# A change to a kernel

A Trainium2 kernel in raw Bass. Each change is traced through the code before it is run; then its result is given, and at the end why.

## The inputs

From the reference program:

~~~python
D_MODEL = 1024
BATCH = 1
SEQ = 256
DEPTH = 2
CHUNK = 64
N_A = DEPTH // 2
N_B = DEPTH - N_A
RET_HEADS = 4
RET_DK = D_MODEL // RET_HEADS
RET_DV = 2 * RET_DK
RET_V = RET_HEADS * RET_DV
MLA_HEADS = 8
QK_NOPE = 128
QK_ROPE = 64
V_HEAD = 128
Q_LORA = 256
KV_LORA = 128
Q_BLOCK = 128
N_EXPERTS = 16
N_GROUPS = 4
EXPERTS_PER_GROUP = N_EXPERTS // N_GROUPS
TOP_K = 2
D_EXPERT = 512
ROPE_THETA = 10000.0
EPS = 1e-6
kernel_name = "yoco_retention_mla_grouped_moe"
_drawn_inputs = setup_inputs
def setup_inputs(seed: int = 0) -> dict:
    key = jax.random.key(seed)
    ks = jax.random.split(key, 32)
    f32 = jnp.float32
    D = D_MODEL
    def nrm(k, shape, fan_in, mult=1.0):
        return jax.random.normal(k, shape, f32) * (mult * fan_in ** -0.5)
    def gain(k, shape):
        return 1.0 + 0.02 * jax.random.normal(k, shape, f32)
    offset = jax.random.randint(ks[2], (BATCH, 1), 0, 4096, dtype=jnp.int32)
    positions = offset + jnp.arange(SEQ, dtype=jnp.int32)[None, :]
    return {
        "x": jax.random.normal(ks[0], (BATCH, SEQ, D), f32),
        "c": jax.random.normal(ks[1], (BATCH, D), f32),
        "positions": positions,
        "w_mod": nrm(ks[3], (DEPTH, D, 6 * D), D, 0.5),
        "b_mod": 0.02 * jax.random.normal(ks[4], (DEPTH, 6 * D), f32),
        "norm_mix": gain(ks[5], (DEPTH, D)),
        "norm_ffn": gain(ks[6], (DEPTH, D)),
        "ret_w_in": nrm(ks[7], (N_A, D, 2 * D + 2 * RET_V), D),
        "ret_w_out": nrm(ks[8], (N_A, RET_V, D), RET_V),
        "w_mod_kv": nrm(ks[9], (D, 2 * D), D, 0.5),
        "b_mod_kv": 0.02 * jax.random.normal(ks[10], (2 * D,), f32),
        "norm_kv": gain(ks[11], (D,)),
        "mla_w_kv_a": nrm(ks[12], (D, KV_LORA + QK_ROPE), D),
        "mla_kv_norm": gain(ks[13], (KV_LORA,)),
        "mla_w_kv_b": nrm(ks[14], (KV_LORA, MLA_HEADS * (QK_NOPE + V_HEAD)), KV_LORA),
        "mla_w_q_a": nrm(ks[15], (N_B, D, Q_LORA), D),
        "mla_q_norm": gain(ks[16], (N_B, Q_LORA)),
        "mla_w_q_b": nrm(ks[17], (N_B, Q_LORA, MLA_HEADS * (QK_NOPE + QK_ROPE)), Q_LORA),
        "mla_w_o": nrm(ks[18], (N_B, MLA_HEADS * V_HEAD, D), MLA_HEADS * V_HEAD),
        "router_w": nrm(ks[19], (D, N_EXPERTS), D),
        "router_b": 0.01 * jax.random.normal(ks[20], (N_EXPERTS,), f32),
        "moe_w_gate": nrm(ks[21], (DEPTH, N_EXPERTS, D, D_EXPERT), D),
        "moe_w_up": nrm(ks[22], (DEPTH, N_EXPERTS, D, D_EXPERT), D),
        "moe_w_down": nrm(ks[23], (DEPTH, N_EXPERTS, D_EXPERT, D), D_EXPERT),
        "final_norm": gain(ks[24], (D,)),
    }
def setup_inputs(seed=0):
    import zlib
    import numpy as np
    out = dict(_drawn_inputs(seed))
    spreads = {}
    factors = {'b_mod_kv': 4.69,
     'norm_kv': 8.0,
     'mla_kv_norm': 8.0,
     'mla_q_norm': 8.0,
     'final_norm': 2.86}
    for name, (base, spread) in spreads.items():
        noise = np.random.default_rng([zlib.crc32(name.encode()), seed]).standard_normal(out[name].shape)
        drawn = base * np.exp(spread * noise) if base else spread * noise
        out[name] = __import__('jax').numpy.asarray(drawn.astype(out[name].dtype))
    for name, factor in factors.items():
        out[name] = (out[name] * factor).astype(out[name].dtype)
    return out
~~~

## The kernel

This version passes the check below. Parts that the changes do not touch are left out, as marked.

~~~python
from contextlib import ExitStack
import numpy as np
import concourse.bass as bass
from concourse import mybir
F32 = mybir.dt.float32
I32 = mybir.dt.int32
ALU = mybir.AluOpType
ACT = mybir.ActivationFunctionType
AX = mybir.AxisListType
P = 128
D = 1024
KT = D // P
# ... lines 13 to 16 left out
MH, NOPE, ROPE, VH = 8, 128, 64, 128
HALF = ROPE // 2
QL, KVL = 256, 128
# ... lines 20 to 41 left out
def constants():
    c = np.zeros((P, C_ALL), np.float32)
    i = np.arange(P)
    c[:, C_IDENT:C_IDENT + P] = np.eye(P)
    c[:, C_TRI:C_TRI + P] = i[:, None] < i[None, :]
    c[:, C_ONES:C_ONES + P] = 1
    c[:, C_SLOT:C_SLOT + SLOTS] = np.arange(SLOTS) + 1
    c[:, C_OVER:C_OVER + ROUNDS - 1] = SLOTS * np.arange(1, ROUNDS) + 0.5
    c[:, C_TOKEN:C_TOKEN + TT] = 2 * (i[:, None] + P * np.arange(TT)) - NO_ROW
    c[:, C_BACK:C_BACK + 2 * TT] = (2 * (i[:, None, None] + P * np.arange(TT)[:, None]) + np.arange(2)).reshape(P, -1) - NO_ROW
    for e in range(NE):
        c[e::32, C_SUM4 + e] = 1
    c[:, C_ROW + P - 1] = 1
    j = np.arange(EG)
    c[:, C_EARLIER:C_EARLIER + EG * EG] = np.where(j[None, :] < j[:, None], -np.finfo(np.float32).tiny, 0).reshape(-1)
    c[:, C_FREQ] = 10000.0 ** (-i / P)
    c[:, C_FREQ + 1] = np.tile(10000.0 ** (-i[:HALF] / HALF), P // HALF)
    n = np.arange(SEQ)
    for h in range(RH):
        g = np.log1p(-(2.0 ** (-5.0 - h)))
# ... lines 62 to 75 stand in the diff
        FOLDED[(_v, _half)] = len(FOLDED) + 1
MOD_STORED = {}
for _v, _w in enumerate(MODV):
    for _half in range(2 if _w in GATES or 2 * _v < FIRST_MOD else 0):
        MOD_STORED[(_v, _half)] = len(MOD_STORED) + 1
FOLDED_ALL = [max(n for (w, _), n in FOLDED.items() if w == v) for v in range(len(MODV))]
N_ROWS, N_LATE = 15, 5
# ... lines 83 to 89 stand in the diff
    ROUND_MODS.append(list(range(_m, _m + MODS_PER_ROUND[_r])))
    _m += len(ROUND_MODS[-1])
    if _r >= EARLY:
        STREAM.append(("win", _r))
    if _r > EARLY:
        STREAM += [("mod", m) for m in ROUND_MODS[-1]]
    elif _r == EARLY:
        STREAM += [("mod", m) for m in range(FIRST_MOD, _m)]
assert _m == LATE_MOD
STREAM += [("wout", i) for i in range(4)]
N_RET = len(STREAM)
# ... lines 101 to 108 stand in the diff
def build_kernel(nc, t, out):
    with ExitStack() as ctx:
        def sb(name, shape, dt=F32):
            return ctx.enter_context(nc.sbuf_tensor(name, shape, dt))
        def sem(name):
            return ctx.enter_context(nc.semaphore(name))
        ring = sb("ring", [P, RING, 4096])
        h = sb("h", [P, TT, D])
        y = sb("y", [P, TT, D])
        xnT = sb("xnT", [P, KT, SEQ])
        acc = sb("acc", [P, TT, D])
        gate = sb("gate", [P, 4, D])
        part = sb("part", [P, 2, D])
        cst = sb("cst", [P, C_ALL])
        rows, late = acc[0:N_ROWS, 0, :], acc[0:N_LATE, 1, :]
        gains = sb("gains", [3, P])
        cols = sb("cols", [P, KT, N_ROWS])
        cols_n = sb("cols_n", [P, KT, N_ROWS])
        gcol = sb("gcol", [P, KT, N_LATE])
# ... lines 128 to 139 left out
        turned = sb("turned", [P, len(ROW_PAIRS), 2, KT])
# ... lines 141 to 229 left out
        bank = [ctx.enter_context(nc.psum_tensor(f"bank{i}", [P, 512], F32)) for i in range(8)]
        mla_bank = bank[4:] + bank[:4]
        att_bank = [mla_bank[7], mla_bank[0], mla_bank[5]]
# ... lines 233 to 256 left out
        scales_ready, rows_copied, vecs_turned, vecs_ready, vecs_in, ffn_added = (
            sem(n) for n in ("scales_ready", "rows_copied", "vecs_turned", "vecs_ready", "vecs_in", "ffn_added"))
        mod_step, mod_sum, mod_folded, mod_stored = (
            sem(n) for n in ("mod_step", "mod_sum", "mod_folded", "mod_stored"))
# ... lines 261 to 266 left out
        h_turned, ht_act, ht_dve, prep_ready, fixed_done, fixed_copied = (
            sem(n) for n in ("h_turned", "ht_act", "ht_dve", "prep_ready", "fixed_done", "fixed_copied"))
# ... lines 269 to 289 left out
        S = {n: sem(n) for n in MOE}
# ... lines 291 to 301 left out
        def _(sp):
            def source(kind, n):
                if kind == "mod":
                    m, b = MODV[n // 2]
# ... lines 306 to 315 left out
                if kind == "kva":
                    return t["mla_w_kv_a"].rearrange("(p k) n -> p k n", p=P)
                if kind == "qa":
                    return t["mla_w_q_a"][0].rearrange("(p k) n -> p k n", p=P)
                if kind == "kvb":
                    return t["mla_w_kv_b"].rearrange("(k p) n -> p k n", p=P)
                if kind == "qb":
# ... lines 323 to 344 left out
            def released(i):
                kind, n = STREAM[i] if i < N_RET else MLA_ITEMS[i - MLA_AT]
                s, v = {"mod": (mod_sum, n + 1), "win": (win_done, 2 * n + 2), "wout": (wo_used, n + 1),
                        "kva": (kr_raw, 1), "qa": (qa_raw, 1), "kvb": (kv_done, 8), "qb": (qb_done, 6),
                        "wo0": (wo_used, 4), "wo1": (mix_done, 8)}[kind]
# ... lines 350 to 358 left out
            first("mod", 0)
            first("mod", 1)
            first("win", 0, (0,))
            first("win", 1, (0,))
            first("mod", 2)
            released(0)
            first("mod", 3)
            first("win", 2, (0,))
            for r in range(EARLY):
                first("win", r, (1,))
            for i in range(AT[("win", EARLY)], N_RET):
                kind, n = STREAM[i]
                released(i - RING)
                load(i, source(kind, n))
            for l in range(2):
                base = MOE_AT[l]
                def ahead(j):
                    released(base - RING + j)
                    load(base + j, matrix(l, 0, j))
                last = matrix(l, 0, 5)
                def outside_down():
                    if l == 0:
                        sp.wait_ge(o_done, 2 * RH)
                    else:
# ... lines 383 to 394 stand in the diff
                sp.wait_ge(h_ready, 4 * l + 4)
                sp.dma_start(down1[1], last[:, 1]).then_inc(spare_in[1], 16)
                sp.wait_ge(bounds_ready, l + 1)
                def reload(i, pair, begun):
                    for f in range(2):
                        sp.wait_ge((S["gate_half"], S["gate_done"])[f], begun)
                        for j in range(2):
                            load(i + j, matrix(l, pair, j), (f,))
                    for j in range(2, 4):
                        freed(j, begun)
                        load(i + j, matrix(l, pair, j))
                    freed(4, begun)
                    for f in range(2):
                        for j in range(4, 6):
                            load(i + j, matrix(l, pair, j), (f,))
                def freed(j, begun):
                    if j == 0:
# ... lines 412 to 453 left out
                if l == 0:
                    total = sp.value_load(bounds[l][0:1, PAIRS:PAIRS + 1], min_val=PAIRS, max_val=ROUNDS * PAIRS * (l + 1))
                    for j, (kind, n) in enumerate(MLA_ITEMS):
# ... lines 457 to 466 left out
        def _(pe):
# ... lines 468 to 498 left out
            def mod_parts_of(m):
                i = AT[("mod", m)]
# ... lines 501 to 513 left out
            def gate_sum(v, n, b=None):
                if b is None and (v > FIRST_MOD // 2 or n):
                    pe.wait_ge(mod_stored, MOD_STORED[(v, n)] - 1)
                b = bank[5] if b is None else b
                pe.matmul(b[:], ones, part[:, v % 2, n * 512:(n + 1) * 512], start=True, stop=True).then_inc(mod_folded, 1)
            def row_sum(v, b):
                pe.wait_ge(mod_sum, 2 * v + 2)
                at = C_ROW + P - 1 - ROW_OF[v][1]
                for g in range(2):
                    ins = pe.matmul(b[32 * g:32 * g + 32, :], cst[:, at:at + 32], part[:, v % 2, g * 512:(g + 1) * 512],
                                    start=(ROW_OF[v][1] == 0), stop=(ROW_OF[v][1] == 1))
                ins.then_inc(mod_folded, 1)
            def mod_gather(m):
                v, half = divmod(m, 2)
                if half == 0:
                    if MODV[v - 1] in GATES and 2 * (v - 1) >= FIRST_MOD:
                        gate_sum(v - 1, 1)
                    return
                if MODV[v] in GATES:
                    pe.wait_ge(mod_sum, m + 1)
                    gate_sum(v, 0)
                    return
                g, r = ROW_OF[v]
                if g and r == 0:
                    pe.wait_ge(rows_copied, g)
                row_sum(v, bank[4])
            def turn_ffn(g, b):
                pe.wait_ge(rows_copied, g + 1)
# ... lines 542 to 596 left out
            for r in range(EARLY, 12):
# ... lines 598 to 637 left out
                if r == 9:
                    pe.wait_ge(mod_stored, MOD_STORED[(5, 1)])
# ... lines 640 to 656 left out
                        ins = pe.matmul(bank[2 * tt + n][:], yT(4 * i + kk)[:, tok(tt)], w[:, kk, n * 512:(n + 1) * 512],
                                        start=(i == 0 and kk == 0), stop=(i == 3 and kk == 3))
                    if i == 3:
                        ins.then_inc(mix_done, 1)
                return ins
            pe.wait_ge(yT_copied, 6)
            wout(0, 0)
            wout(1, 0)
            turn_head(3, 0)
            pe.wait_ge(o_norm, 8)
            wout(0, 1).then_inc(wo_used, 1)
            turn_head(3, 1)
            wout(1, 1).then_inc(wo_used, 1)
            wout(2, 0)
            wout(2, 1).then_inc(wo_used, 1)
            pe.wait_ge(yT_copied, 8)
            wout(3, 0)
            wout(3, 1)
            def fixed_logits(l, b):
                pe.wait_ge(prep_ready, l + 1)
                pe.wait_ge(rows_copied, 3 + l)
                pe.matmul(b[:, 0:NE], ones, shifted[:], start=True, stop=True).then_inc(fixed_done, 1)
            fixed_logits(0, bank[4])
            def experts(l):
                n = 1 + 2 * l
                begin0 = pe.value_load(bounds[0][0:1, PAIRS:PAIRS + 1], min_val=PAIRS, max_val=ROUNDS * PAIRS) if l else 0
                def turn_h(tt, f):
                    for j in range(4):
                        k = 4 * f + j
                        at = bank[(5, 6, 7, 4)[2 * tt + f]][:, j * P:(j + 1) * P]
                        if tt == 1 and f == 1 and j >= 2:
                            at = bank[6][:, (j - 2) * P:(j - 1) * P]
                        ins = pe.transpose(at, h[:, tt, k * P:(k + 1) * P], ident)
                    ins.then_inc(h_turned, 1)
                def logits_of(tt, f):
                    for k in range(4 * f, 4 * f + 4):
                        g = 32 * (k % 4)
                        ins = pe.matmul(bank[5][g:g + 32, tok(tt)], wrm[:, k, :], xnT[:, k, tok(tt)], start=(f == 0), stop=(f == 1))
                    return ins
                pe.wait_ge(fixed_copied, l + 1)
                pe.wait_ge(h_ready, 4 * l + 2)
# ... lines 698 to 720 left out
                else:
                    pe.wait_ge(mod_sum, N_MOD)
                    gate_sum(13, 0, bank[1])
                    gate_sum(13, 1, bank[2])
# ... lines 725 to 737 left out
                def rounds(pair, begin, end, here, w, last=False):
                    chosen_slots = pick_last if last else pick
                    with pe.Fori(begin, end) as u:
# ... lines 741 to 797 left out
                        if l:
                            pe.wait_ge(mod_stored, MOD_STORED[(13, 1)])
# ... lines 800 to 866 left out
            kva = item("kva", 0)[:, 0:KT * 192].rearrange("p (k n) -> p k n", k=KT)
            pe.wait_ge(xn_dve, 8)
            pe.wait_ge(xn_act, 8)
            for tt in range(TT):
                for k in range(KT):
                    ins = pe.matmul(mla_bank[4][:, tt * KVL:(tt + 1) * KVL], hnT[:, k, tok(tt)], kva[:, k, 0:KVL],
                                    start=(k == 0), stop=(k == KT - 1))
            ins.then_inc(ck_raw, 1)
            for f in range(2):
                pe.wait_ge(rope_w, f + 1)
                for k in range(KT):
                    ins = pe.matmul(mla_bank[5][:, f * SEQ:(f + 1) * SEQ], kr_w[:, f, k, :], hnT[:, k, :],
                                    start=(k == 0), stop=(k == KT - 1))
            ins.then_inc(kr_raw, 1)
            qa = item("qa", 0)[:, 0:KT * QL].rearrange("p (k n) -> p k n", k=KT)
            pe.wait_ge(xn_dve, 12)
            pe.wait_ge(xn_act, 12)
            for tt in range(TT):
                for k in range(KT):
                    ins = pe.matmul(mla_bank[6][:, tt * QL:(tt + 1) * QL], xnT[:, k, tok(tt)], qa[:, k, :],
                                    start=(k == 0), stop=(k == KT - 1))
# ... lines 888 to 895 stand in the diff
            ins.then_inc(lat_turned, 1)
            pe.wait_ge(lat_norm, 4)
            for j in range(2):
                for tt in range(TT):
                    ins = pe.transpose(mla_bank[0][:, (2 * j + tt) * P:(2 * j + tt + 1) * P], qn[:, tt, j * P:(j + 1) * P], ident)
            ins.then_inc(lat_turned, 1)
            kvb = item("kvb", 0)[:, 0:2048].rearrange("p (h n) -> p h n", h=MH)
# ... lines 903 to 909 stand in the diff
            pe.wait_ge(kr_mult, 2)
            pe.wait_ge(qaT_ready, 2)
            for tt in range(TT):
                for n in range(2):
                    b = (5, 6, 7, 0)[2 * tt + n]
                    ins = pe.matmul(mla_bank[b][:], ckT[:, tok(tt)], kvb[:, 4 * n:4 * n + 4, NOPE:NOPE + VH], start=True, stop=True)
                    ins.then_inc(kv_done, 1)
            qb = item("qb", 0)[:, 0:2 * 1536].rearrange("p (k h n) -> p k h n", k=2, h=MH)
            pe.wait_ge(kv_act, 4)
            pe.wait_ge(kv_dve, 4)
            for f in range(2):
                pe.wait_ge(rope_w, 3 + f)
                for g in range(2):
                    for k in range(2):
                        ins = pe.matmul(mla_bank[5 + f][:, g * SEQ:(g + 1) * SEQ],
                                        qr_w[:, f, k, g * P:(g + 1) * P],
                                        qaT[:, k, :], start=(k == 0), stop=(k == 1))
                ins.then_inc(qb_done, 1)
            for b in range(4):
# ... lines 929 to 932 left out
                for j in range(2):
                    for k in range(2):
                        ins = pe.matmul(mla_bank[1 + b][:, j * SEQ:(j + 1) * SEQ], qb[:, k, 2 * b + j, 0:NOPE], qaT[:, k, :],
# ... lines 936 to 949 left out
            def turn_probs(hd):
                b = mla_bank[1 + hd % 2]
# ... lines 952 to 957 left out
            def attend(hd):
                b = mla_bank[3 + hd % 2]
# ... lines 960 to 974 left out
                if hd + 2 < MH:
                    scores(hd + 2)
                turn_probs(hd)
                if hd:
                    attend(hd - 1)
            attend(MH - 1)
            pe.wait_ge(att_exp, 2 * MH)
            pe.wait_ge(oT_ready, MH)
            for i in range(2):
                w = item(f"wo{i}", 0).rearrange("p (k n) -> p k n", k=4)
                for tt in range(TT):
                    for n in range(2):
                        for kk in range(4):
                            ins = pe.matmul(mla_bank[(5, 7, 0, 4)[2 * tt + n]][:], oT[:, 4 * i + kk, tok(tt)],
                                            w[:, kk, n * 512:(n + 1) * 512],
                                            start=(i == 0 and kk == 0), stop=(i == 1 and kk == 3))
                        if i == 1:
# ... lines 992 to 1001 stand in the diff
                            fixed_logits(1, mla_bank[3])
            experts(1)
        @block.scalar
        def _(act):
            A = act.activation
            act.dma_start(cst[:, 0:C_DECAY], t["constants"][:, 0:C_DECAY]).then_inc(cst_in, 16)
            act.dma_start(rows[13:15, :], t["norm_mix"]).then_inc(small_in, 16)
            act.dma_start(posi, t["positions"].to_broadcast([P, SEQ])).then_inc(pos_in, 16)
            act.dma_start(late[0:2, :], t["b_mod_kv"].rearrange("(r c) -> r c", c=D)).then_inc(gains_in, 16)
            act.dma_start(late[2:4, :], t["norm_ffn"]).then_inc(gains_in, 16)
            act.dma_start(late[4:5, :], t["norm_kv"].unsqueeze(0)).then_inc(gains_in, 16)
            act.dma_start(gains[0:1, :], t["mla_kv_norm"].rearrange("(r c) -> r c", c=P)).then_inc(gains_in, 16)
            act.dma_start(gains[1:3, :], t["mla_q_norm"].rearrange("l (r c) -> (l r) c", c=P)).then_inc(gains_in, 16)
            def late_loads():
                act.dma_start(cst[:, C_DECAY:C_ALL], t["constants"][:, C_DECAY:C_ALL]).then_inc(decay_in, 16)
                act.wait_ge(wr_cleared, 1)
                act.dma_start(wr[:, :, 0:NE], t["router_w"].rearrange("(k p) n -> p k n", p=P)).then_inc(router_in, 16)
# ... lines 1019 to 1044 left out
            A(cpad[:, :, 0], cols[:, :, 0], ACT.Silu).then_inc(c_silu, 1)
# ... lines 1046 to 1051 left out
            def copy_rows(g, b):
                act.wait_ge(mod_folded, FOLDED_ALL[ROW_PAIRS[g][1]])
                if g == 2:
                    act.wait_ge(vecs_in, 64)
                    act.wait_ge(vecs_turned, 1)
                A(row_tile[g], b[0:64, :], ACT.Copy).then_inc(rows_copied, 1)
                act.wait_ge(rows_copied, g + 1)
                if g:
                    act.wait_ge(vecs_in, 32 * g)
                for r in range(2):
                    act.dma_start(turned[:, g, r, :], row_tile[g][r:64:32, :].rearrange("g (p k) -> g p k", k=KT)).then_inc(vecs_in, 16)
            def modulate_half(f):
                act.wait_ge(scales_ready, f + 1)
                act.wait_ge(mod_stored, 2 * f + 2)
# ... lines 1066 to 1078 left out
            for r in range(12):
                hd = (r - 4) // 2
                if r >= 4 and r % 2 == 0:
                    for tt in range(TT):
                        act.wait_ge(win_done, 2 * r + tt + 1)
                        if hd >= 2:
                            act.wait_ge(o_done, 2 * (hd - 1))
                        A(vh[:, hd % 2, tt, :], bank[tt][:], ACT.Copy).then_inc(v_copied, 1)
                    if hd:
                        copy_head(hd - 1, 0)
                if r >= 4 and r % 2 == 1:
                    for tt in range(TT):
                        act.wait_ge(win_done, 2 * r + tt + 1)
                        if hd:
                            act.wait_ge(yh_ready, 2 * hd)
                        A(sg[:, tt, :].rearrange("p (k j) -> p j k", k=4), bank[2 + tt][:].rearrange("p (j k) -> p j k", k=4),
                          ACT.Silu).then_inc(g_silu, 1)
                if r >= 4 and r % 2 == 0 and hd:
                    copy_head(hd - 1, 1)
# ... lines 1098 to 1108 stand in the diff
                    act.wait_ge(rt_sq, 3 * l + sq)
                    A(root[:, tt:tt + 1], msq[:, sq - 1:sq], ACT.Sqrt, bias=bias, scale=1.0 / D).then_inc(rt_root, 1)
                def copy_turned(b, q):
                    act.wait_ge(h_turned, 4 * l + q + 1)
                    A(xnT[:, 4 * (q % 2):4 * (q % 2) + 4, tok(q // 2)], bank[b][:].rearrange("p (k s) -> p k s", k=4), ACT.Copy).then_inc(ht_act, 1)
                act.wait_ge(h_ready, 4 * l + 2)
                A(y[:, 0, :], h[:, 0, :], ACT.Square, accum_out=msq[:, 0:1]).then_inc(rt_sq, 1)
                root_of(0, 1, eps[:])
                act.wait_ge(fixed_done, l + 1)
                A(fixed[:], bank[(4, 7)[l]][:, 0:NE], ACT.Copy).then_inc(fixed_copied, 1)
                act.wait_ge(h_ready, 4 * l + 3)
                A(y[:, 1, 0:512], h[:, 1, 0:512], ACT.Square, accum_out=msq[:, 1:2]).then_inc(rt_sq, 1)
                copy_turned(5, 0)
                copy_turned(6, 1)
                act.wait_ge(h_ready, 4 * l + 4)
                A(y[:, 1, 512:1024], h[:, 1, 512:1024], ACT.Square, accum_out=msq[:, 2:3]).then_inc(rt_sq, 1)
                act.wait_ge(rstd_ready, 3 * l + 2)
# ... lines 1126 to 1131 left out
                def round_of(u, last):
                    act.wait_ge(S["gathered"], u * 2 + 2)
                    for j in range(4):
                        k = 4 + j
                        ins = A(xgT[:, k, :], bank[5][:, tok(j)], ACT.Identity,
                                bias=modc[:, MOD_COL[l] + 24 + k:MOD_COL[l] + 25 + k],
# ... lines 1138 to 1161 left out
            modulate(2, hnT, 4, MOD_COL[2])
            modulate(2, xnT, 2, MOD_COL[1])
            for tt in range(TT):
                act.wait_ge(ck_raw, 1)
                A(cn[:, tt, :], mla_bank[4][:, tt * KVL:(tt + 1) * KVL], ACT.Square, accum_out=msq[:, tt:tt + 1]).then_inc(lat_sq, 1)
            for tt in range(TT):
                act.wait_ge(qa_raw, 1)
                A(qn[:, tt, :], mla_bank[6][:, tt * QL:(tt + 1) * QL], ACT.Square, accum_out=msq[:, 2 + tt:3 + tt]).then_inc(lat_sq, 1)
# ... lines 1170 to 1172 left out
            A(ckT, mla_bank[7][:, 0:SEQ], ACT.Copy, scale=lat_gain[:, 0:1]).then_inc(ckT_ready, 1)
            for b in (1, 3):
                act.wait_ge(kv_done, b)
                A(knT[:, 2 * (b - 1):2 * b, :], mla_bank[b][:].rearrange("p (k s) -> p k s", k=2), ACT.Copy).then_inc(kv_act, 1)
            for b in (0, 2):
                act.wait_ge(kv_done, 4 + b + 1)
                A(vm[:, b // 2, 0:512], mla_bank[5 + b][:], ACT.Copy).then_inc(kv_act, 1)
            for b in (1, 3):
                act.wait_ge(qb_done, 2 + b)
                A(qnT[:, 2 * (b - 1):2 * b, :], mla_bank[b][:].rearrange("p (k s) -> p k s", k=2), ACT.Copy).then_inc(qb_act, 1)
# ... lines 1183 to 1187 left out
                for tt in range(TT):
                    s = slice(0, P) if tt == 0 else slice(P, P + SEQ)
                    A(prob[:, hd % 2, s], b[:, s], ACT.Exp, bias=smax[:, hd % 3, tt:tt + 1], scale=SOFT,
                      accum_out=ssum[:, hd % 2, tt:tt + 1]).then_inc(att_exp, 1)
            def head_turned(hd):
                act.wait_ge(prob_turned, hd + 1)
                if hd >= 2:
                    act.wait_ge(att_o, hd - 1)
                A(probT[:, hd % 2, :], mla_bank[1 + hd % 2][:, 0:384], ACT.Copy).then_inc(probT_ready, 1)
            def head_out(hd):
                act.wait_ge(att_o, hd + 1)
                A(oT[:, hd, :], mla_bank[3 + hd % 2][:, 0:SEQ], ACT.Copy).then_inc(oT_ready, 1)
            head_exp(0)
            for hd in range(MH):
                if hd + 1 < MH:
                    head_exp(hd + 1)
                head_turned(hd)
# ... lines 1205 to 1211 stand in the diff
        def _(dve):
            own = Count(dstep)
            def inverse_rms(n, tt):
                one = slice(tt, tt + 1)
                dve.wait_ge(squares, n + tt + 1)
                dve.tensor_scalar(var[:, one], msq[:, one], 1.0 / D, EPS, ALU.mult, ALU.add).then_inc(meansq, 1)
                dve.wait_ge(roots, n + tt + 1)
                own.step(dve, dve.reciprocal(rstd[:, one], root[:, one]))
            def normed(n):
                for tt in range(TT):
                    inverse_rms(n, tt)
                    o, a = y[:, tt, :], h[:, tt, :]
                    if n:
                        o, a = o.rearrange("p (k j) -> p j k", k=KT), a.rearrange("p (j k) -> p j k", k=KT)
                    dve.tensor_scalar(o, a, rstd[:, tt:tt + 1], None, ALU.mult).then_inc(y_ready, 1)
            def modulate(n, dst, which, shift):
                for b in (0, 2):
# ... lines 1229 to 1237 left out
            dve.tensor_copy(cols[:].rearrange("p k v -> p (k v)"), bank[4][:, 0:KT * N_ROWS]).then_inc(cols_copied, 1)
# ... lines 1239 to 1245 left out
            dve.tensor_copy(gcol[:].rearrange("p k v -> p (k v)"), bank[5][:, 0:KT * N_LATE]).then_inc(gcol_copied, 1)
# ... lines 1247 to 1249 left out
            def scales(which, scol, gain):
                scale_steps.step(dve, dve.scalar_tensor_tensor(scale[:, which, :], modc[:, scol:scol + 8], 1.0,
                                                               gain, ALU.add, ALU.mult))
            def first_store(m):
# ... lines 1254 to 1256 left out
                dve.tensor_tensor(modc[:, KT * b + 4 * v:KT * b + 4 * v + 4], bank[(6, 6, 4, 5)[m]][:, 4 * f:4 * f + 4],
                                  cols_n[:, 4 * v:4 * v + 4, 1 + b], ALU.add).then_inc(mod_stored, 1)
            def first_scales(f):
                k = slice(4 * f, 4 * f + 4)
                dve.wait_ge(mod_stored, 2 * f + 1)
                scale_steps.step(dve, dve.scalar_tensor_tensor(scale[:, 0, k], modc[:, KT + 4 * f:KT + 4 * f + 4], 1.0,
                                                               cols_n[:, k, 13], ALU.add, ALU.mult))
            def modulate_half(f):
                dve.wait_ge(mod_stored, 2 * f + 2)
# ... lines 1266 to 1294 left out
            def mod_main(m, ks=(0, 1, 2, 3)):
                v, half = divmod(m, 2)
                i = AT[("mod", m)]
                w = slot(i).rearrange("p (k n) -> p k n", k=4)
                o = part[:, v % 2, :]
                if ks[0] == 0:
                    for f in range(2):
                        dve.wait_ge(landed[f][i % RING], 16 * (i // RING + 1))
                    if half == 0:
                        dve.wait_ge(mod_folded, FOLDED_ALL[v - 2])
                for k in ks:
                    c = cpad[:, 4 * half + k, 0:1]
                    if half == 0 and k == 0:
                        ins = dve.tensor_scalar(o, w[:, k, :], c, None, ALU.mult)
                    else:
                        ins = dve.scalar_tensor_tensor(o, w[:, k, :], c, o, ALU.mult, ALU.add)
                    if half == 0 or k < 3:
                        steps.step(dve, ins)
                if ks[-1] < 3:
                    return
                if half == 0:
                    dve.sem_inc(mod_sum, 1)
                else:
                    ins.then_inc(mod_sum, 1)
            def gate_store(v, n, b=None):
                dve.wait_ge(mod_folded, FOLDED[(v, n)])
                dve.wait_ge(gb_in, 16 * 4)
                o = gate[:, GATES[MODV[v]], n * 512:(n + 1) * 512]
                b = bank[5] if b is None else b
                dve.tensor_tensor(o, b[:], o, ALU.add).then_inc(mod_stored, 1)
            def vectors(g, bias):
                c = (MOD_COL[0] + 3 * KT, MOD_COL[2], MOD_COL[1], MOD_COL[1] + 3 * KT)[g]
                dve.wait_ge(vecs_in, 32 * (g + 1))
                dve.tensor_tensor(modc[:, c:c + 16].rearrange("p (r k) -> p r k", r=2), turned[:, g], bias.rearrange("p k v -> p v k"),
                                  ALU.add).then_inc(vecs_ready, 1)
                dve.wait_ge(vecs_ready, g + 1)
# ... lines 1331 to 1341 left out
            def mod_store(m):
                v, half = divmod(m, 2)
                if half == 0:
                    if MODV[v - 1] in GATES:
                        gate_store(v - 1, 1)
                elif MODV[v] in GATES:
                    gate_store(v, 0)
            for m in (2, 3):
                i = AT[("mod", m)]
# ... lines 1351 to 1366 left out
            for r in range(12):
                hd = (r - 4) // 2
                for m in ROUND_MODS[r]:
                    mod_main(m)
# ... lines 1371 to 1395 left out
                    dve.tensor_scalar(var[:, 0:2], mv[:, :, 1], EPS, None, ALU.add).then_inc(o_var, 1)
                    dve.wait_ge(o_root, hd + 1)
                    own.step(dve, dve.reciprocal(rstd[:, 0:2], root[:, 0:2]))
                    if hd:
                        dve.wait_ge(yh_turned, 2 * hd)
                    for tt in range(TT):
                        dve.tensor_scalar(on[:, tt, :].rearrange("p (k j) -> p j k", k=4), bank[2 + tt][:].rearrange("p (j k) -> p j k", k=4),
                                          mv[:, tt, 0:1], rstd[:, tt:tt + 1], ALU.subtract, ALU.mult).then_inc(o_norm, 1)
                    for tt in range(TT):
                        dve.wait_ge(o_norm, 2 * hd + tt + 1)
                        dve.wait_ge(g_silu, 2 * hd + tt + 1)
                        dve.tensor_tensor(on[:, tt, :], on[:, tt, :], sg[:, tt, :], ALU.mult).then_inc(yh_ready, 1)
            vectors(0, cols[:, :, 4:6])
            scales(1, MOD_COL[0] + 32, gcol[:, :, 2])
            ffn_vectors(0, bank[5])
            router_prep(0)
            vectors(1, gcol[:, :, 0:2])
# ... lines 1413 to 1418 stand in the diff
                    s = slice(n * 512, (n + 1) * 512)
                    dve.wait_ge(mix_done, 4 * l + i + 1)
                    dve.tensor_tensor(acc[:, tt, s], bank[banks[i]][:], gate[:, 2 * l, s], ALU.mult).then_inc(h_prod, 1)
                for i in range(3):
                    weighted(i)
                dve.wait_ge(rt_root, 2 * l + 1)
                dve.reciprocal(rstd[:, 0:1], root[:, 0:1]).then_inc(rstd_ready, 1)
                dve.wait_ge(rt_sq, 3 * l + 2)
                dve.tensor_scalar(msq[:, 3:4], msq[:, 1:2], 1.0 / D, EPS, ALU.mult, ALU.add).then_inc(rstd_ready, 1)
                weighted(3)
                dve.wait_ge(h_prod, 4 * l + 4)
                s = slice(512, 1024)
                dve.tensor_tensor(h[:, 1, s], h[:, 1, s], acc[:, 1, s], ALU.add).then_inc(h_ready, 1)
            def experts(l):
                n = 1 + 2 * l
                dve.wait_ge(h_turned, 4 * l + 3)
                dve.tensor_copy(xnT[:, 0:4, tok(1)], bank[7][:].rearrange("p (k s) -> p k s", k=4)).then_inc(ht_dve, 1)
# ... lines 1436 to 1504 left out
                if l:
                    gate_store(13, 0, bank[1])
                    gate_store(13, 1, bank[2])
# ... lines 1508 to 1517 left out
                def round_of(u, last):
                    dve.wait_ge(S["gathered"], u * 2 + 1)
                    for k in range(4):
                        ins = dve.tensor_scalar(xgT[:, k, :], bank[4][:, tok(k)], scale[:, 1 + 2 * l, k:k + 1],
                                                modc[:, MOD_COL[l] + 24 + k:MOD_COL[l] + 25 + k], ALU.mult, ALU.add)
# ... lines 1523 to 1535 left out
                    for n2 in range(2):
                        s = slice(n2 * 512, (n2 + 1) * 512)
                        dve.wait_ge(S["down_done"], u * 2 + n2 + 1)
                        dve.scalar_tensor_tensor(yg[:, s], bank[6 + n2][:], info[:, 1:2], gate[:, 2 * l + 1, s],
                                                 ALU.mult, ALU.mult).then_inc(S["yg_ready"], 1)
                    if last:
                        dve.wait_ge(back_in, 32 * (l + 1))
                        into_h(u)
                def bound(i, least):
                    return dve.value_load(bounds[l][0:1, i:i + 1], min_val=least, max_val=ROUNDS * PAIRS * (l + 1))
                with dve.Fori(bound(0, 0) if l else 0, bound(PAIRS - 1, PAIRS - 1)) as u:
                    round_of(u, False)
                with dve.Fori(bound(PAIRS - 1, PAIRS - 1), bound(PAIRS, PAIRS)) as u:
                    round_of(u, True)
                if l == 0:
                    own.step(dve, dve.tensor_copy(boundf[:, 0:1], boundf[:, PAIRS:PAIRS + 1]))
            mixed(0, (0, 1, 2, 3))
            experts(0)
# ... lines 1554 to 1561 stand in the diff
                dve.tensor_tensor(mprod[:, i, :].rearrange("p (f s) -> p f s", f=2),
                                  mla_bank[5][:].rearrange("p (f s) -> p f s", f=2), w, ALU.mult).then_inc(kr_mult, 1)
            dve.wait_ge(lat_sq, 4)
            dve.tensor_scalar(var[:, 0:2], msq[:, 0:2], 1.0 / KVL, EPS, ALU.mult, ALU.add).then_inc(lat_ms, 1)
            dve.tensor_scalar(var[:, 2:4], msq[:, 2:4], 1.0 / QL, EPS, ALU.mult, ALU.add).then_inc(lat_ms, 1)
            dve.wait_ge(lat_root, 1)
            own.step(dve, dve.reciprocal(rstd[:, 0:4], root[:, 0:4]))
            for tt in range(TT):
                dve.tensor_scalar(cn[:, tt, :], mla_bank[4][:, tt * KVL:(tt + 1) * KVL], rstd[:, tt:tt + 1], None, ALU.mult).then_inc(lat_norm, 1)
            for tt in range(TT):
                dve.tensor_scalar(qn[:, tt, :], mla_bank[6][:, tt * QL:(tt + 1) * QL], rstd[:, 2 + tt:3 + tt], None, ALU.mult).then_inc(lat_norm, 1)
# ... lines 1573 to 1588 stand in the diff
                for i in range(2):
# ... lines 1590 to 1596 stand in the diff
            def head_max(hd):
                b = att_bank[hd % 3]
                m = smax[:, hd % 3, :]
                dve.wait_ge(att_score, hd + 1)
                if hd >= 3:
                    dve.wait_ge(att_exp, 2 * (hd - 2))
                for s in (slice(CH, P), slice(P + 3 * CH, P + 4 * CH)):
                    dve.tensor_scalar(b[0:CH, s], b[0:CH, s], -3e38, None, ALU.add).then_inc(att_masked, 1)
                for tt, s in enumerate((slice(0, P), slice(P, P + SEQ))):
                    dve.wait_ge(att_masked, 2 * hd + tt + 1)
                    dve.tensor_reduce(m[:, tt:tt + 1], b[:, s], AX.X, ALU.max).then_inc(att_top, 1)
                dve.wait_ge(att_top, 2 * hd + 2)
                dve.tensor_scalar(m, m, -SOFT, None, ALU.mult).then_inc(att_max, 1)
            def head_scale(hd):
                dve.wait_ge(att_exp, 2 * (hd + 1))
                own.step(dve, dve.reciprocal(srec[:, hd % 2, :], ssum[:, hd % 2, :]))
                for tt, s in enumerate((slice(0, P), slice(P, P + SEQ))):
                    dve.tensor_scalar(prob[:, hd % 2, s], prob[:, hd % 2, s], srec[:, hd % 2, tt:tt + 1], None,
                                      ALU.mult).then_inc(att_prob, 1)
            head_max(0)
            head_max(1)
            for hd in range(MH):
# ... lines 1619 to 1629 stand in the diff
            experts(1)
            dve.wait_ge(fn_in, 16)
            for tt in range(TT):
                inverse_rms(4, tt)
                dve.scalar_tensor_tensor(acc[:, tt, :], h[:, tt, :], rstd[:, tt:tt + 1], gate[:, 0, :],
                                         ALU.mult, ALU.mult).then_inc(h_ready, 1)
        @block.gpsimd
        def _(pool):
            pool.memset(cpad[:].rearrange("p k n -> p (k n)"), 0.0).then_inc(cpad_cleared, 1)
            pool.memset(wr[:].rearrange("p k n -> p (k n)"), 0.0).then_inc(wr_cleared, 1)
            for n in range(8):
                pool.wait_ge(rope_mult, n + 1)
                r, b = n // 2, n % 2
                dst = (qT, kT)[r % 2]
                k = 4 * (r // 2) + 2 * b
                pool.tensor_tensor(dst[:, k, :], prod[:, 0, 0:SEQ], prod[:, 1, SEQ:2 * SEQ], ALU.subtract)
                pool.tensor_tensor(dst[:, k + 1, :], prod[:, 1, 0:SEQ], prod[:, 0, SEQ:2 * SEQ], ALU.add).then_inc(rope_done, 1)
# ... lines 1647 to 1747 left out
            kva = slot(MLA_AT)[:, 0:KT * 192].rearrange("p (k n) -> p k n", k=KT)
            for f in range(2):
                pool.wait_ge(landed[f][MLA_AT % RING], 16 * (MLA_AT // RING + 1))
            for f in range(2):
                src = kva[:, :, KVL + f * HALF:KVL + (f + 1) * HALF]
                pool.tensor_copy(kr_w[:, f].rearrange("p k (c n) -> p k c n", c=4),
                                 src.unsqueeze(2).to_broadcast([P, KT, 4, HALF])).then_inc(rope_w, 1)
            qb = slot(MLA_AT + 3)[:, 0:3072].rearrange("p (k h n) -> p k h n", k=2, h=MH)
            for f in range(2):
                pool.wait_ge(landed[f][(MLA_AT + 3) % RING], 16 * ((MLA_AT + 3) // RING + 1))
            for f in range(2):
                pool.tensor_copy(qr_w[:, f].rearrange("p k (h n) -> p k h n", h=MH),
                                 qb[:, :, :, NOPE + f * HALF:NOPE + (f + 1) * HALF]).then_inc(rope_w, 1)
# ... lines 1761 to 1789 left out
~~~

## The check

Each version is built for the chip and then run in the instruction-level simulator with its race detector on. The run must end, and the outputs must be finite and agree with the reference within bounds. A version can fail by a data race, a semaphore race, a deadlock, NaN or inf, wrong values, a read of memory that it has not written, or a refusal by the build. The simulator fills memory that was never written with NaN and refuses most reads of bytes that still belong to an earlier tile.

## Change 1, to the kernel above

~~~diff
--- before.py
+++ after.py
@@ -62,14 +62,14 @@
         d = n[None, :] - i[:, None]
         c[:, C_DECAY + h * SEQ:C_DECAY + (h + 1) * SEQ] = np.where(d >= 0, np.exp(g * np.maximum(d, 0)), 0) * RDK ** -0.5
     return c
-MODV = [(0, 0), (0, 1), (0, 2), (0, 3), (0, 4), (0, 5), (2, 0), (2, 1)] + [(1, i) for i in range(6)]
+MODV = [(0, 0), (0, 1), (0, 2), (0, 3), (0, 4), (0, 5), (2, 0), (2, 1)] + [(1, i) for i in (0, 1, 3, 4, 2, 5)]
 FIRST_MOD = 4
 N_MOD = 2 * len(MODV)
 MOD_COL = {0: 0, 1: 48, 2: 96}
 GATES = {(0, 2): 0, (0, 5): 1, (1, 2): 2, (1, 5): 3}
-ROW_PAIRS = [(3, 4), (6, 7), (8, 9), (11, 12)]
+ROW_PAIRS = [(3, 4), (6, 7), (8, 9), (10, 11)]
 ROW_OF = {v: (g, r) for g, pair in enumerate(ROW_PAIRS) for r, v in enumerate(pair)}
-LATE_MOD = 20
+LATE_MOD = 24
 FOLDED = {}
 for _v, _w in enumerate(MODV):
     for _half in range(2 if _w in GATES or 2 * _v < FIRST_MOD else 1):
@@ -83,7 +83,7 @@
 WIN = [0, 2, 1, 3] + [b for h in range(RH) for b in (4 + h, 8 + h)]
 EARLY = 3
 STREAM = [("mod", 0), ("mod", 1), ("win", 0), ("win", 1), ("win", 2), ("mod", 2), ("mod", 3)]
-MODS_PER_ROUND = (0, 0, 0, 1, 2, 2, 2, 2, 2, 2, 2, 1)
+MODS_PER_ROUND = (0, 0, 0, 2, 3, 2, 3, 2, 3, 2, 3, 0)
 ROUND_MODS = []
 _m = FIRST_MOD
 for _r in range(12):
@@ -101,8 +101,7 @@
 OUTSIDE = 4
 ARENA = 11520
 MLA_AT = N_RET + 6 * PAIRS - OUTSIDE
-MLA_ITEMS = [("kva", 0), ("qa", 0), ("kvb", 0), ("qb", 0)] + [("mod", m) for m in range(LATE_MOD, LATE_MOD + 6)]
-MLA_ITEMS += [("wo0", 0), ("wo1", 0)] + [("mod", m) for m in range(LATE_MOD + 6, N_MOD)]
+MLA_ITEMS = [("kva", 0), ("qa", 0), ("kvb", 0), ("qb", 0)] + [("mod", m) for m in range(LATE_MOD, N_MOD)] + [("wo0", 0), ("wo1", 0)]
 MOE_AT = [N_RET, MLA_AT + len(MLA_ITEMS)]
 AT = {item: i for i, item in enumerate(STREAM)}
 AT.update({item: MLA_AT + i for i, item in enumerate(MLA_ITEMS)})
@@ -383,12 +382,9 @@
                         sp.wait_ge(att_o, MH)
                     sp.dma_start(down0.rearrange("p (a k) n -> p a k n", a=2), matrix(l, 0, 4)).then_inc(spare_in[0], 16)
                     sp.dma_start(down1[0], last[:, 0]).then_inc(spare_in[1], 16)
-                if l:
-                    outside_down()
                 for j in range(4):
                     ahead(j)
-                if l == 0:
-                    outside_down()
+                outside_down()
                 for j in range(2):
                     released(base - 2 + j)
                     load(base + 4 + j, matrix(l, 1, j))
@@ -888,8 +884,8 @@
             ins.then_inc(qa_raw, 1)
             pe.wait_ge(mod_sum, LATE_MOD + 2)
             pe.wait_ge(kr_mult, 2)
-            gate_sum(10, 0, mla_bank[5])
-            gate_sum(10, 1, mla_bank[3])
+            gate_sum(12, 0, mla_bank[5])
+            gate_sum(12, 1, mla_bank[3])
             pe.wait_ge(lat_norm, 2)
             for tt in range(TT):
                 ins = pe.transpose(mla_bank[7][:, tok(tt)], cn[:, tt, :], ident)
@@ -903,7 +899,7 @@
             pe.wait_ge(ckT_ready, 1)
             for b in range(4):
                 if b == 2:
-                    pe.wait_ge(mod_stored, MOD_STORED[(10, 1)])
+                    pe.wait_ge(mod_stored, MOD_STORED[(12, 1)])
                 for j in range(2):
                     ins = pe.matmul(mla_bank[1 + b][:, j * SEQ:(j + 1) * SEQ], kvb[:, 2 * b + j, 0:NOPE], ckT, start=True, stop=True)
                 ins.then_inc(kv_done, 1)
@@ -992,10 +988,6 @@
                             ins.then_inc(mix_done, 1)
                         elif tt == 1 and n == 1:
                             ins.then_inc(wo_used, 1)
-                        if (i, tt, n) == (0, 0, 0):
-                            row_sum(11, mla_bank[6])
-                        if (i, tt, n) == (0, 1, 1):
-                            row_sum(12, mla_bank[6])
                         if (i, tt, n) == (1, 0, 0):
                             turn_ffn(3, mla_bank[2])
                         if (i, tt, n) == (1, 1, 0):
@@ -1098,11 +1090,11 @@
                 if r >= 4 and r % 2 == 1:
                     act.wait_ge(o_var, hd + 1)
                     A(root[:, 0:2], var[:, 0:2], ACT.Sqrt).then_inc(o_root, 1)
-                if r in (7, 9):
-                    copy_rows(0 if r == 7 else 1, bank[4])
+                if r in (5, 7, 9):
+                    copy_rows((r - 5) // 2, bank[4])
             copy_head(3, 0)
             copy_head(3, 1)
-            copy_rows(2, bank[4])
+            copy_rows(3, bank[4])
             def experts(l):
                 n = 1 + 2 * l
                 def root_of(tt, sq, bias):
@@ -1205,7 +1197,6 @@
                 if hd:
                     head_out(hd - 1)
             head_out(MH - 1)
-            copy_rows(3, mla_bank[6])
             experts(1)
             squares_of(4)
         @block.vector
@@ -1413,6 +1404,8 @@
             scales(4, MOD_COL[2] + 8, gcol[:, :, 4])
             vectors(2, cols[:, :, 7:9])
             scales(2, MOD_COL[1] + 8, cols[:, :, 14])
+            vectors(3, cols[:, :, 10:12])
+            scales(3, MOD_COL[1] + 32, gcol[:, :, 3])
             def mixed(l, banks):
                 def weighted(i):
                     tt, n = i // 2, i % 2
@@ -1554,8 +1547,8 @@
             normed(2)
             modulate(2, hnT, 4, MOD_COL[2])
             modulate(2, xnT, 2, MOD_COL[1])
-            mod_main(20)
-            mod_main(21)
+            mod_main(24)
+            mod_main(25)
             dve.wait_ge(kr_raw, 1)
             for i in range(2):
                 w = trig[:, 1, i:i + 1, :].to_broadcast([P, 2, SEQ])
@@ -1573,16 +1566,16 @@
             dve.wait_ge(lat_turned, 2)
             for j in range(2):
                 dve.tensor_scalar(qaT[:, j, :], mla_bank[0][:, j * SEQ:(j + 1) * SEQ], lat_gain[:, 1 + j:2 + j], None, ALU.mult).then_inc(qaT_ready, 1)
-            gate_store(10, 0, mla_bank[5])
-            gate_store(10, 1, mla_bank[3])
+            gate_store(12, 0, mla_bank[5])
+            gate_store(12, 1, mla_bank[3])
             for b in (2, 4):
-                mod_main(22, (b // 2 - 1,))
+                mod_main(26, (b // 2 - 1,))
                 dve.wait_ge(kv_done, b)
                 dve.tensor_copy(knT[:, 2 * (b - 1):2 * b, :], mla_bank[b][:].rearrange("p (k s) -> p k s", k=2)).then_inc(kv_dve, 1)
             for b in (1, 3):
                 dve.wait_ge(kv_done, 4 + b + 1)
                 dve.tensor_copy(vm[:, b // 2, 512:1024], mla_bank[(5, 6, 7, 0)[b]][:]).then_inc(kv_dve, 1)
-            mod_main(22, (2, 3))
+            mod_main(26, (2, 3))
             dve.wait_ge(kr_ready, 5)
             for f in range(2):
                 dve.wait_ge(qb_done, 1 + f)
@@ -1590,7 +1583,7 @@
                     w = trig[:, 1, i:i + 1, :].to_broadcast([P, 2, SEQ])
                     dve.tensor_tensor(mprod[:, 2 * f + i, :].rearrange("p (f s) -> p f s", f=2),
                                       mla_bank[5 + f][:].rearrange("p (f s) -> p f s", f=2), w, ALU.mult).then_inc(qr_mult, 1)
-            mod_main(23, (0, 1))
+            mod_main(27, (0, 1))
             for b in (2, 4):
                 dve.wait_ge(qb_done, 2 + b)
                 dve.tensor_copy(qnT[:, 2 * (b - 1):2 * b, :], mla_bank[b][:].rearrange("p (k s) -> p k s", k=2)).then_inc(qb_dve, 1)
@@ -1619,11 +1612,7 @@
                 head_scale(hd)
                 if hd + 2 < MH:
                     head_max(hd + 2)
-            mod_main(23, (2, 3))
-            for m in range(24, N_MOD):
-                mod_main(m)
-            vectors(3, cols[:, :, 10:12])
-            scales(3, MOD_COL[1] + 32, gcol[:, :, 3])
+            mod_main(27, (2, 3))
             ffn_vectors(1, mla_bank[2])
             router_prep(1)
             mixed(1, (1, 3, 4, 0))
~~~

### Trace

1. Hunks in order.
 - Constants: layer 1 is reordered, so v=10 is (1,3), v=11 is (1,4), v=12 is gate (1,2) and v=13 is gate (1,5). `ROW_PAIRS[3]` becomes (10, 11) and `LATE_MOD` 24.
 - `MODS_PER_ROUND` changes the stream and round contents.
 - `MLA_ITEMS` has 10 items instead of 14.
 - SP: `outside_down()` moves after `ahead(j)` for l=1.
 - PE: gate sums 10 become 12 on `mla_bank[5]` and `mla_bank[3]`, `MOD_STORED[(12, 1)]` is used, and `row_sum(11)`/`row_sum(12)` on `mla_bank[6]` are removed.
 - ACT: `copy_rows` runs at r=5, 7, 9 for g=0, 1, 2 and then `copy_rows(3, bank[4])`; the late `copy_rows(3, mla_bank[6])` is gone.
 - DVE: `vectors(3)`/`scales(3)` move before the first MoE, mods 20..23 become 24..27, and the loop over mods 24.. is removed.

2. Counts. 4 + (2+3+2+3+2+3+2+3) = 24, so `assert _m == LATE_MOD` holds. Rounds are r3 [4,5], r4 [6,7,8], r5 [9,10], r6 [11,12,13], r7 [14,15], r8 [16,17,18], r9 [19,20], r10 [21,22,23], r11 []. `FOLDED` gives v2: 5,6; v3: 7; v4: 8; v5: 9,10; v6..v9: 11..14; v10: 15; v11: 16; v12: 17,18; v13: 19,20. `MOD_STORED` gives (12,0),(12,1) = 9,10 and (13,0),(13,1) = 11,12. PE issues folds in that order.

3. Columns. `vectors(3, cols[:, :, 10:12])` writes `MOD_COL[1] + 3 * KT`, the columns of (1,3),(1,4). `first_store` uses bias index `1 + b`, so layer 1 starts at row 7 and items 3,4 are rows 10,11. With `ROW_PAIRS[3]` = (10, 11) the data agree.

4. Ring. `load(base + 4 + j)` after `released(base - 2 + j)` gives RING = 6. The stream was 36 items and is now 40. `MOE_AT[0]` moves from 36 to 40; `MOE_AT[1]` was 36+6*PAIRS-4+14 and is now 40+6*PAIRS-4+10, the same number. For l=1 the last six items are mods 24..27, wo0, wo1, so `ahead(0..3)` waits `mod_sum` 25..28, then come `wo_used` 4 and `mix_done` 8. Does `ahead(3)` block something that DVE needs? `mod_main(27, (2, 3))` follows the head loop, and its slot was loaded in the MLA loads, so `mod_sum` 28 arrives without `outside_down`. The down matrices are needed only in the MoE. `outside_down` still waits `att_o`. No cycle is visible.

5. For l=0 the last six items are mod23, win11 and wout0..3. `mod_sum` 24 comes in DVE round 10 and `win_done` 24 in round 11. The final four positions are unchanged.

6. `part` reuse. `mod_main` half 0 waits `FOLDED_ALL[v - 2]`. m=8 (r4) needs fold 6, which `mod_gather(6)` produces, now in the same round. `gate_sum(2, 1)` there needs `mod_stored` 5, from `mod_store(5)`, a round 3 mod. Whether PE reaches that gather before it needs later DVE work of round 4 is in omitted lines; no cycle is shown. m=12 needs fold 8 (m=9, r5); m=14 needs 10 (m=12, r6); m=18 needs 12 (m=15, r7); m=22 needs 14 (m=19, r9). Those come from earlier rounds. m=24 needs 15 and m=26 needs 16, both long done.

7. ACT row copies. g=0 needs fold 8 (m=9, r5) and runs at r=5. g=1 needs fold 12 (m=15, r7) and runs at r=7. g=2 needs fold 14 (m=19, r9) and runs at r=9. It also waits `vecs_turned` 1; the `turn_ffn` call that supplies it is omitted, near the `if r == 9` line, so whether it comes in time is not shown. Next, PE `row_sum(10)` waits `rows_copied` 3 through `if g and r == 0: pe.wait_ge(rows_copied, g)`, which protects `bank[4]` from being overwritten before copy g=2 is done.

8. The fourth group in `bank[4]`. `row_sum(10)` at m=21 and `row_sum(11)` at m=23 write `bank[4][0:64]`, and `copy_rows(3, bank[4])` reads it: `A(row_tile[g], b[0:64, :], ACT.Copy).then_inc(rows_copied, 1)`, raising `rows_copied` from 3 to 4. What is the next writer of `bank[4]`, and what does it wait for? PE issues `fixed_logits(0, bank[4])`:
 - `pe.wait_ge(prep_ready, l + 1)`, value 1;
 - `pe.wait_ge(rows_copied, 3 + l)`, value 3;
 - `pe.matmul(b[:, 0:NE], ones, shifted[:], start=True, ...)`.
 Before the change, three copies preceded this point, so value 3 meant that the last reader of `bank[4]` had finished; the fourth copy was from `mla_bank[6]`. Now value 3 is reached by copy g=2 at r=9. The wait no longer covers copy g=3.

9. Does another wait order it? PE's `pe.wait_ge(yT_copied, 8)` before `wout(3, 0)` is met by `copy_head(3, 1)`, which ACT issues before `copy_rows(3, bank[4])`, so it says nothing about the later copy. `o_norm` comes from DVE, as does `prep_ready`. `router_prep(0)` stands ahead of `vectors(1)`, `vectors(2)` and `vectors(3)`; only the last waits `vecs_in` 128, which would imply the g=3 copy. The body of `router_prep` is omitted, but it belongs to group 0's vectors, and nothing printed ties it to `rows_copied` 4. `copy_rows(3)` itself waits `mod_folded` 16, ordering the copy after `row_sum(11)` but not before the logits. `fixed_done` is waited by ACT later, in program order after the copy, which does not hold PE back.

10. Overlap. The copy reads partitions 0..63 and all 512 columns; the matmul writes 128 partitions and columns 0:16. They share bytes and quadrants 0 and 1 of one bank. The Trainium skill's PSUM page says that TensorE writing and ScalarE reading one bank × quadrant at once is a `PSUM_COLLISION`, so a semaphore must separate them. In likely timing ACT copies while PE runs `wout(3, ...)`, so values may still be right, but the order is accidental.

11. Remaining places. For l=1, `rows_copied` 4 is already met before MLA. `fixed_logits(1, mla_bank[3])` and `turn_ffn(3, mla_bank[2])` no longer depend on a late copy in `mla_bank[6]`. `gate_sum(12, ...)` after `pe.wait_ge(mod_sum, LATE_MOD + 2)` = 26 sees v=12 complete, and `gate_store(12, ...)` precedes the reuse guarded by `MOD_STORED[(12, 1)]` = 10. `mod_main(26)` writes `part[:, 1]`, last folded at 16; gate 13 is summed after `mod_sum` 28.

12. Weighing. The unordered pair ACT read of `bank[4]` in `copy_rows(3, bank[4])` against the PE write in `fixed_logits(0, bank[4])` exists on every schedule that the printed waits allow. The possible stalls of steps 6 and 7 rest on omitted lines and rank lower. The forecast is that the race detector reports this PSUM pair.

Verdict before the run: it fails with a data race (chance of passing: 10 in 100).

### Result

The version failed with a data race.

~~~text
PsumBankConflict: PSUM bank conflict (core 0): PE WRITE(bank4) and the earlier Activation READ(bank4) both use PSUM bank 4, partitions 0-31, and nothing orders them: the earlier instruction is Activation instruction #66 and engine PE is only synchronized with Activation instructions through #65.
Prior Instruction I-3244 : ACT Activation wait:S[mod_folded]>=16 out=[dt.float32@row_late_set:[[512, 64], [1, 512]]] in=[dt.float32@bank4_set:[[512, 64], [1, 512]], 0, 1, 0] func=ActivationFunctionType.Copy  update:S[rows_copied]++1
Current Instruction I-1167 :  PE Matmult wait:S[rows_copied]>=3 out=[dt.float32@bank4_set:[[512, 128], [1, 16]]] in=[dt.float32@shifted_set:[[16, 128], [1, 16]], dt.float32@cst_set+256:[[1770, 128], [1, 128]]] start_tensor_calc=True stop_tensor_calc=True tile_size=(128, 128) tile_position=(0, 0)  update:S[fixed_done]++1
~~~

## Trying a fix

Step 8 found this fault: ACT I-3244, waiting `mod_folded` 16, is `copy_rows(3, bank[4])`; PE I-1167, waiting `rows_copied` 3, is `fixed_logits(0, bank[4])`. ACT #66 is that copy. The wait must count four copies, placed at the bank's next writer.

~~~diff
--- before.py
+++ after.py
@@ -671,5 +671,5 @@
             def fixed_logits(l, b):
                 pe.wait_ge(prep_ready, l + 1)
-                pe.wait_ge(rows_copied, 3 + l)
+                pe.wait_ge(rows_copied, 4)
                 pe.matmul(b[:, 0:NE], ones, shifted[:], start=True, stop=True).then_inc(fixed_done, 1)
             fixed_logits(0, bank[4])
~~~

With the value 4, the matmul follows the last copy of `bank[4]`. That copy needs only fold 16 and earlier head work, all issued by PE before the logits, so no cycle appears; layer 1 already waited for 4. The remaining risk is hidden storage: `row_late`, now written before the first MoE and read by `turn_ffn(3, mla_bank[2])` much later, may share bytes with other tensors. That lowers an otherwise good chance. Chance of passing: 66 in 100.

The patched version passed the check.

The run confirms that waiting for `rows_copied` 4 orders the last copy of `bank[4]` before the logits, so the patch cures the fault; it was not run on a chip. It rules out the overlap of that copy with the first logits, and keeps the whole change. The copy needs more than the try names: in program order it also follows `copy_rows(2, bank[4])`, which waits for DMAs through `vecs_in` 64, and head work that waits for DVE. That no cycle arises rested partly on left-out lines, such as the body of `copy_head`; the passing run settles it. The forecast's worry over `row_late` guessed at left-out storage lines; the check found no fault there.

## Why change 1 failed

The rule is that a write to a PSUM bank must be ordered after another engine's earlier reads of the same bank and quadrant; where a counting wait alone gives that order, its value must include the last such read. Before the change three copies read bank 4 and the fourth read `mla_bank[6]`, so `3 + l` was 3 exactly at the last reader. After the change the fourth copy reads bank 4 too, and 3 is reached one copy too early.

A chip is exposed too: the Trainium skill's PSUM page gives `PSUM_COLLISION` and mostly wrong read data for such a pair. Whether the two would meet in time was not run.

The trace in hindsight. The forecast was right, by the true cause. Steps 8 and 9 decided it, and both hold. Recounted: the rounds sum to 20, giving 24; fold 16 is v=11; `MOD_STORED[(12, 1)]` is 10. Step 9 rested partly on the omitted body of `router_prep`; the message settles that nothing there ordered the pair. Steps 6 and 7 left open stalls on omitted lines, among them `vecs_turned`; the patched version, which differs only in the wait, shows that they cause no failure. Step 4's reading of the `outside_down()` move is settled likewise.

To carry over. When a change adds or moves a read of a PSUM bank ahead of that bank's next writer, recount the semaphore value that writer waits for, since a threshold that once meant the last reader may now be met one copy early.
